# A change to a kernel

A Trainium2 kernel in Tile. Each change is traced through the code before it is run; then its result is given, and at the end why.

## The inputs

From the reference program:

~~~python
D_MODEL = 1024
BATCH = 1
SEQ = 128
DEPTH = 4
DEC_BATCH = 1
DEC_SEQ = 256
PAST_LEN = 128
GRID_W = 64
N_MIXERS = 3
N_LRU_LAYERS = (DEPTH + 2) // 3
N_SC_LAYERS = (DEPTH + 1) // 3
N_POOL_LAYERS = DEPTH // 3
D_RNN = D_MODEL
N_LRU_BLOCKS = 16
LRU_BLOCK = D_RNN // N_LRU_BLOCKS
LRU_CONV_W = 4
LRU_PAD_L = 2
LRU_PAD_R = 1
LRU_C = 8.0
SC_CONV_W = 3
POOL_WINDOWS = (2, 4, 8, 16)
N_POOL_GROUPS = 4
POOL_GROUP = D_MODEL // N_POOL_GROUPS
D_FF = 4 * D_MODEL
ALPHA = (2.0 * DEPTH) ** 0.25
BETA = (8.0 * DEPTH) ** -0.25
LN_EPS = 1e-5
kernel_name = 'hybrid_rglru_shortconv_pool_diffusion_step'
_drawn_inputs = setup_inputs
def setup_inputs(seed: int = 0) -> dict:
    key = jax.random.key(seed)
    ks = jax.random.split(key, 32)
    f32 = jnp.float32
    def nrm(k, shape, s):
        return jax.random.normal(k, shape, f32) * s
    u = jax.random.uniform(ks[20], (N_LRU_LAYERS, 2, D_RNN), f32, minval=0.9, maxval=0.999)
    sig = u ** (1.0 / LRU_C)
    lam = jnp.log(sig) - jnp.log1p(-sig)
    return {
        'x_prompt': nrm(ks[0], (BATCH, SEQ, D_MODEL), 1.0),
        'x_sample': nrm(ks[1], (DEC_BATCH, DEC_SEQ, D_MODEL), 1.0),
        'state_lru': nrm(ks[2], (DEC_BATCH, N_LRU_LAYERS, 2, D_RNN), 0.5),
        'c': nrm(ks[3], (DEC_BATCH, D_MODEL), 1.0),
        'c_ctx': nrm(ks[4], (D_MODEL,), 1.0),
        'w_mod': nrm(ks[5], (DEPTH, D_MODEL, 6 * D_MODEL), D_MODEL ** -0.5),
        'b_mod': nrm(ks[6], (DEPTH, 6 * D_MODEL), 0.02),
        'ln_g': 1.0 + nrm(ks[7], (DEPTH, 2, D_MODEL), 0.02),
        'ln_b': nrm(ks[8], (DEPTH, 2, D_MODEL), 0.02),
        'mlp_w1': nrm(ks[9], (DEPTH, D_MODEL, D_FF), D_MODEL ** -0.5),
        'mlp_b1': nrm(ks[10], (DEPTH, D_FF), 0.02),
        'mlp_w2': nrm(ks[11], (DEPTH, D_FF, D_MODEL), BETA * D_FF ** -0.5),
        'mlp_b2': nrm(ks[12], (DEPTH, D_MODEL), 0.02),
        'lru_w_in': nrm(ks[13], (N_LRU_LAYERS, D_MODEL, 2 * D_RNN), D_MODEL ** -0.5),
        'lru_conv_w': nrm(ks[14], (N_LRU_LAYERS, LRU_CONV_W, D_RNN), LRU_CONV_W ** -0.5),
        'lru_conv_b': nrm(ks[15], (N_LRU_LAYERS, D_RNN), 0.02),
        'lru_w_a': nrm(ks[16], (N_LRU_LAYERS, 2, N_LRU_BLOCKS, LRU_BLOCK, LRU_BLOCK), LRU_BLOCK ** -0.5),
        'lru_b_a': nrm(ks[17], (N_LRU_LAYERS, 2, D_RNN), 0.02),
        'lru_w_x': nrm(ks[18], (N_LRU_LAYERS, 2, N_LRU_BLOCKS, LRU_BLOCK, LRU_BLOCK), LRU_BLOCK ** -0.5),
        'lru_b_x': nrm(ks[19], (N_LRU_LAYERS, 2, D_RNN), 0.02),
        'lru_lambda': lam,
        'lru_w_out': nrm(ks[21], (N_LRU_LAYERS, D_RNN, D_MODEL), BETA * D_RNN ** -0.5),
        'sc_w_in': nrm(ks[22], (N_SC_LAYERS, D_MODEL, 3 * D_MODEL), D_MODEL ** -0.5),
        'sc_conv_w': nrm(ks[23], (N_SC_LAYERS, SC_CONV_W, D_MODEL), SC_CONV_W ** -0.5),
        'sc_w_out': nrm(ks[24], (N_SC_LAYERS, D_MODEL, D_MODEL), BETA * D_MODEL ** -0.5),
        'pool_w': nrm(ks[25], (N_POOL_LAYERS, N_POOL_GROUPS, POOL_GROUP, POOL_GROUP), BETA * POOL_GROUP ** -0.5),
        'pool_scale': 1.0 + nrm(ks[26], (N_POOL_LAYERS, D_MODEL), 0.1),
    }
def setup_inputs(seed=0):
    import zlib
    import numpy as np
    out = dict(_drawn_inputs(seed))
    spreads = {}
    factors = {'mlp_b1': 4.834, 'mlp_b2': 3.475, 'lru_b_a': 8.0, 'lru_b_x': 8.0, 'pool_scale': 3.84}
    for name, (base, spread) in spreads.items():
        noise = np.random.default_rng([zlib.crc32(name.encode()), seed]).standard_normal(out[name].shape)
        drawn = base * np.exp(spread * noise) if base else spread * noise
        out[name] = __import__('jax').numpy.asarray(drawn.astype(out[name].dtype))
    for name, factor in factors.items():
        out[name] = (out[name] * factor).astype(out[name].dtype)
    return out
~~~

## The kernel

This version passes the check below. Parts that the changes do not touch are left out, as marked.

~~~python
import heapq
import math
from contextlib import ExitStack
import numpy as np
import concourse.bass as bass
import concourse.tile as tile
from concourse import mybir
from concourse._compat import with_exitstack
F32 = mybir.dt.float32
F32R = mybir.dt.float32r
I32 = mybir.dt.int32
AF = mybir.ActivationFunctionType
ALU = mybir.AluOpType
P = 128
D = 1024
C = D // P
DEPTH = 4
TP = 128
TS = 256
T = TP + TS
DFF = 4 * D
ALPHA = (2.0 * DEPTH) ** 0.25
LN_EPS = 1e-5
GRID_W = 64
WINDOWS = (2, 4, 8, 16)
CONDS = ((0, TP), (TP, T))
LG = 388
LB = 392
LRU_SEG = ((0, TP, 0), (TP + 3, TP + 3 + TS, TP))
SCB = T + 3
PG = T + 8
PBUF = T + 24
BLK = 16
def ktouter(ms, kts):
    return [(k, m) for k in kts for m in ms]
def mouter(ms, kts):
    return [(k, m) for m in ms for k in kts]
# ... lines 38 to 41 left out
ORD_LIN = ktouter([8, 9, 0, 1], K8) + mouter([10, 11, 2, 3, 12, 13, 4, 5, 14, 15, 6, 7], K8)
ORD_LOUT = (
# ... lines 44 to 51 left out
SC_M = [m for c in range(8) for m in (8 + c, 16 + c, c)]
ORD_SCIN = ktouter(SC_M[:4], K8) + mouter(SC_M[4:], K8)
ORD_OUT = mouter(range(8), K8)
ORD_POOL = [(2 * g + k, 2 * g + m) for g in range(4) for m in range(2) for k in range(2)]
PCOLS = {}
_n = 0
for _name, _w in (
# ... lines 59 to 70 left out
    ("lam", 2 * C * 2),
    ("edge", 2 * C * 2 * 3),
    ("h0b", 2 * C),
    ("scw", C * 3),
    ("psc", C * 2),
):
    PCOLS[_name] = (_n, _n + _w)
    _n += _w
NPAR = _n
NEARLY = PCOLS["pos"][1]
RAW_BUFS = 4
W_BUFS = 4
@with_exitstack
def backbone_kernel(ctx, tc, xT, inv, par, wmod0, wmod, w1, w2, lin, lgate, lout, scin, scout, poolw, y_out, st_out):
    nc = tc.nc
    act, vec, gp, pe = nc.scalar, nc.vector, nc.gpsimd, nc.tensor
    const = ctx.enter_context(tc.tile_pool(name="const", bufs=1))
    rawp = ctx.enter_context(tc.tile_pool(name="rawp", bufs=RAW_BUFS))
    wp = ctx.enter_context(tc.tile_pool(name="wp", bufs=W_BUFS))
    hidp = ctx.enter_context(tc.tile_pool(name="hidp", bufs=16))
    hp = ctx.enter_context(tc.tile_pool(name="hp", bufs=8))
    tmpp = ctx.enter_context(tc.tile_pool(name="tmpp", bufs=9))
    psp = ctx.enter_context(tc.tile_pool(name="psp", bufs=7, space=bass.MemoryType.PSUM))
    psg = ctx.enter_context(tc.tile_pool(name="psg", bufs=1, space=bass.MemoryType.PSUM))
    uid = [0]
    def nm(s):
        uid[0] += 1
        return f"{s}_{uid[0]}"
    def acc():
        return psp.tile([P, 512], F32, tag="acc", name=nm("acc"))
    def tmp(n=T):
        return tmpp.tile([P, LB], F32, tag="tmp", name=nm("tmp"))[:, :n]
    def cst(n, name, dt=F32):
        return const.tile([P, n], dt, tag=name, name=name)
    items = []
    def X(fn):
        items.append(("x", fn))
    def G(ap, fn):
        items.append(("g", ap, fn))
    def W(ap, tiles):
        raw = ["raw", ap, (len(tiles) + 7) // 8]
        for i in range(0, len(tiles), 8):
            items.append(("w", raw, i // 8, tiles[i : i + 8]))
    def SPLIT(*ks):
        items.append(("s", ks))
    tickno = [0]
    heap = []
    seq = [0]
    def defer(n, fn):
        seq[0] += 1
        heapq.heappush(heap, (tickno[0] + n, seq[0], fn))
    def tick():
        tickno[0] += 1
        while heap and heap[0][0] <= tickno[0]:
            heapq.heappop(heap)[2]()
    def flush():
        while heap:
            heapq.heappop(heap)[2]()
    def mm3(ps, hi, lo, xs, first, last, lazy=None):
        xhi, xlo = xs
        pe.matmul(ps, lhsT=hi, rhs=xhi, start=first, stop=False)
        pe.matmul(ps, lhsT=lo, rhs=xhi, start=False, stop=False)
        late = lambda: pe.matmul(ps, lhsT=hi, rhs=xlo, start=False, stop=last)
        if lazy is None:
            late()
        else:
            lazy.append(late)
    def linear(blocks, order, rhs, n, done, kt, wide=0):
        open_ = {}
        lazy, fin = [], []
        def make(i, k, m):
            def f(hi, lo):
                if m not in open_:
                    open_[m] = [acc(), 0]
                ps, cnt = open_[m]
                mm3(ps[:, :n], hi, lo, rhs(k), cnt == 0, cnt == kt - 1, lazy if i < wide else None)
                open_[m][1] += 1
                if cnt == kt - 1:
                    del open_[m]
                    fin.append((m, ps))
                if i >= wide or i % 4 == 3:
                    for g in lazy:
                        g()
                    lazy.clear()
                    for a in fin:
                        done(*a)
                    fin.clear()
            return f
        for i in range(0, len(order), BLK):
            W(blocks[i // BLK], [make(i + t, k, m) for t, (k, m) in enumerate(order[i : i + BLK])])
    def split_hi_lo(src, hi, lo, on_lo=None):
        act.activation(hi, src, AF.Copy)
        (on_lo or vec).tensor_tensor(lo, src, hi.bitcast(F32), op=ALU.subtract)
    par_e = cst(NEARLY, "par_e")
    par_t = cst(NPAR, "par")
    def pv(name):
        a, b = PCOLS[name]
        return par_t[:, a:b]
    ones_s = cst(P, "ones_s")
    ones_m = cst(P, "ones_m")
    sil = const.tile([P, C, 32], F32, tag="sil", name="sil")
    sth = cst(C * 2, "sth")
    ag = cst(DEPTH * 2 * C * 2, "ag")
    ab = cst(DEPTH * 2 * C * 2, "ab")
# ... lines 175 to 181 left out
    ssb = cst(T, "ssb")
    lruA, lruB = cst(2 * LB, "lruA"), cst(2 * LB, "lruB")
    Xt = [cst(T, f"X{c}") for c in range(C)]
    modT = {}
    comb = {}
    def lnv(t, l, j):
        o = (l * 2 + j) * C * 2
        return t[:, o : o + C * 2]
    def col(t, c, k):
        i = 2 * c + k
        return t[:, i : i + 1]
    def lru_col(t, j, c, d):
        i = (j * C + c) * 2 + d
        return t[:, i : i + 1]
# ... lines 196 to 200 left out
        vec.tensor_scalar(sth, sth, 1.0, 0.5, op0=ALU.add, op1=ALU.mult)
# ... lines 202 to 220 left out
        vec.tensor_tensor(y, y, lam, op=ALU.max)
        vec.tensor_scalar(y, y, 85.0, -1.0, op0=ALU.min, op1=ALU.mult)
        vec.tensor_scalar(n, y, 1.4426950408889634, mag, op0=ALU.mult, op1=ALU.add)
# ... lines 224 to 229 left out
        vec.tensor_scalar(e.bitcast(I32), n.bitcast(I32), 23, None, op0=ALU.logical_shift_left)
        stt(e, q, 1.0, e, op0=ALU.add, op1=ALU.mult)
        vec.tensor_scalar(q, e, 2.0, None, op0=ALU.add)
        vec.reciprocal(q, q)
        vec.tensor_tensor(r, e, q, op=ALU.mult)
        vec.tensor_tensor(s2, r, r, op=ALU.mult)
# ... lines 236 to 242 left out
        vec.tensor_scalar(c8q, y, 2.0, None, op0=ALU.mult)
    gps = [None]
    def gemv(l, u):
        def chunk(k):
            def f(raw):
                if k == 0:
                    gps[0] = psg.tile([P, 512], F32, tag="g", name=nm("g"))
                for j in range(4):
                    pe.matmul(
                        gps[0][32 * j : 32 * j + 32, :],
                        lhsT=sil[:, k, :],
                        rhs=raw[:, 512 * j : 512 * j + 512],
                        start=(k == 0),
                        stop=(k == C - 1),
                        tile_position=(0, 32 * j),
                    )
                if k == C - 1:
                    finish(l, u)
            return f
        return [(wmod[l, u, k], chunk(k)) for k in range(C)]
    def finish(l, u):
        m = const.tile([P, 32], F32, tag=f"m{l % 2}{u}", name=f"m{l}{u}")
# ... lines 265 to 276 left out
        def ct(s):
            return const.tile([P, n2], F32, tag=f"{s}{l % 2}", name=f"{s}{l}")
# ... lines 279 to 307 left out
    first_mod = const.tile([P, 32], F32, tag="m00", name="m00")
    first_ps = [None]
    def gemv_first(h):
        def chunk(k):
            def f(raw):
                if k == 0:
                    first_ps[0] = acc()
                for i in range(2):
                    for j in range(4):
                        pe.matmul(
                            first_ps[0][32 * j : 32 * j + 32, :256],
                            lhsT=sil[:, 2 * k + i, :],
                            rhs=raw[:, 1024 * i + 256 * j : 1024 * i + 256 * j + 256],
                            start=(k == 0 and i == 0),
                            stop=(k == 3 and i == 1),
                            tile_position=(0, 32 * j),
                        )
                if k == 3:
                    t = tmp(256)
                    vec.transpose(t, first_ps[0][:, :256])
                    sel = lambda x: x.rearrange("p (s c k) -> p s c k", s=2, k=2)[:, :, 4 * h : 4 * h + 4, :]
                    o = PCOLS["bmod0"][0]
                    vec.tensor_tensor(
                        sel(first_mod),
                        t.rearrange("p (s c k) -> p s c k", s=2, k=32)[:, :, :, 0:2],
                        sel(par_e[:, o : o + 32]),
                        op=ALU.add,
                    )
                    one = first_mod[:, 16 + 8 * h : 24 + 8 * h]
                    vec.tensor_scalar(one, one, 1.0, None, op0=ALU.add)
            return f
        return [(wmod0[h, k], chunk(k)) for k in range(4)]
    gq = []
    for l in range(DEPTH):
        for u in range(3):
            if l or u:
                gq.extend(gemv(l, u))
    gpos = [0]
    def GV(n):
        for _ in range(n):
            if gpos[0] < len(gq):
                G(*gq[gpos[0]])
                gpos[0] += 1
    def spread(start, n):
        n = min(n, len(gq) - gpos[0])
        body = items[start:]
        del items[start:]
        at = [(i + 1) * len(body) // (n + 1) for i in range(n)]
        for i, it in enumerate(body):
            while at and at[0] <= i:
                at.pop(0)
                GV(1)
            items.append(it)
        GV(len(at))
    hcur = {}
    def resid(c, ps, g, segs=((0, TP, 0), (TP, T, TP))):
        for k, (a, b, o) in enumerate(segs):
            n = b - a
            vec.scalar_tensor_tensor(
                Xt[c][:, o : o + n], ps[:, a:b], col(g, c, k), Xt[c][:, o : o + n], op0=ALU.mult, op1=ALU.add
            )
    def ln_evac(idx, segs=((0, TP, 0), (TP, T, TP)), s2eng=None):
        sq = {}
        held = []
        s2eng = s2eng or gp
        def done(c, ps):
            resid(c, ps, comb["g", idx], segs)
            if c == 0:
                def shift():
                    pss = acc()
                    pe.matmul(pss[:, :T], lhsT=ones_s, rhs=Xt[0], start=True, stop=True)
                    act.activation(ssb, pss[:, :T], AF.Copy)
                    for i in range(C):
                        gp.tensor_tensor(Xt[i], Xt[i], ssb, op=ALU.subtract)
                    sq[0] = tmp()
                    act.activation(sq[0], Xt[0], AF.Square)
                    for i in held:
                        stat(i)
                    held.clear()
                defer(3, shift)
            elif 0 in sq:
                stat(c)
            else:
                held.append(c)
        def stat(c):
            sq[c] = tmp()
            act.activation(sq[c], Xt[c], AF.Square)
            if c == 1:
                gp.tensor_tensor(s1t, Xt[0], Xt[1], op=ALU.add)
                s2eng.tensor_tensor(s2t, sq[0], sq[1], op=ALU.add)
            elif c < 7:
                gp.tensor_tensor(s1t, s1t, Xt[c], op=ALU.add)
                s2eng.tensor_tensor(s2t, s2t, sq[c], op=ALU.add)
            else:
                hcur["sq7"] = sq[7]
        return done
    def ln_tail(idx, dst, n_pre=2, n_post=4):
        GV(n_pre)
        def stats():
            m1, m2 = acc(), acc()
            hcur["m"] = (m1, m2)
            pe.matmul(m1[:, :T], lhsT=ones_m, rhs=s1t, start=True, stop=False)
            pe.matmul(m2[:, :T], lhsT=ones_m, rhs=s2t, start=True, stop=False)
            pe.matmul(m1[:, :T], lhsT=ones_m, rhs=Xt[7], start=False, stop=True)
            pe.matmul(m2[:, :T], lhsT=ones_m, rhs=hcur["sq7"], start=False, stop=True)
        X(stats)
        GV(n_post)
        def tail():
            m1, m2 = (t[:, :T] for t in hcur["m"])
            msq, v, y0, w, r = tmp(), tmp(), tmp(), tmp(), tmp()
            def cen(c):
                vec.tensor_tensor(Xt[c], Xt[c], m1, op=ALU.subtract)
            act.activation(msq, m1, AF.Square)
            cen(0)
            vec.scalar_tensor_tensor(v, m2, LN_EPS, msq, op0=ALU.add, op1=ALU.subtract)
            act.activation(y0, v, AF.Abs_reciprocal_sqrt)
            cen(1)
            vec.tensor_tensor(w, v, y0, op=ALU.mult)
            vec.scalar_tensor_tensor(w, w, -0.5, y0, op0=ALU.mult, op1=ALU.mult)
            vec.scalar_tensor_tensor(r, w, 1.5, y0, op0=ALU.add, op1=ALU.mult)
            fin = None
            for c in range(C):
                vec.tensor_tensor(Xt[c], Xt[c], r, op=ALU.mult)
                nxt = dst(c)
                if 1 < c + 2 < C:
                    cen(c + 2)
                if fin:
                    fin()
                fin = nxt
            fin()
        X(tail)
    def mod_h(c, src, gg, bb, out, offs=((0, TP), (TP, T)), on_vec=False):
        for k, (a, b) in enumerate(CONDS):
            o = offs[k][0]
            if on_vec:
                vec.tensor_scalar(
                    out[:, o : o + b - a], src[:, a:b], col(gg, c, k), col(bb, c, k), op0=ALU.mult, op1=ALU.add
                )
            else:
                act.activation(
                    out[:, o : o + b - a], src[:, a:b], AF.Identity, bias=col(bb, c, k), scale=col(gg, c, k)
                )
    def new_h(c, h):
        t = hp.tile([P, 2 * T], F32R, tag="h", name=nm("h"))
        hcur[c] = (t[:, :T], t[:, T:])
        act.activation(t[:, :T], h, AF.Copy)
        return lambda: vec.tensor_tensor(t[:, T:], h, t[:, :T].bitcast(F32), op=ALU.subtract)
    def to_h(idx, kind):
        def dst(c):
            gg, bb = comb["h", idx]
            if kind == "pool":
                mod_h(c, Xt[c], gg, bb, pool_buf[c], offs=((8, 0), (16 + TP, 0)))
                fin = pool_stage(c)
            else:
                h = tmp()
                mod_h(c, Xt[c], gg, bb, h, on_vec=(c == 0))
                fin = new_h(c, h)
            l, j = divmod(idx - 1, 2)
            g = lnv(ag, l, j)
            if j == 0:
                xb = comb["xb", idx]
                for k, (a, b) in enumerate(CONDS):
                    gp.tensor_scalar(
                        Xt[c][:, a:b], Xt[c][:, a:b], col(g, c, k), col(xb, c, k), op0=ALU.mult, op1=ALU.add
                    )
            else:
                xb = lnv(ab, l, j)
                gp.tensor_scalar(Xt[c], Xt[c], col(g, c, 0), col(xb, c, 0), op0=ALU.mult, op1=ALU.add)
            return fin
        return dst
    def final_y(c):
        g, b = lnv(pv("lng"), DEPTH - 1, 1), lnv(pv("lnb"), DEPTH - 1, 1)
        act.activation(Xt[c], Xt[c], AF.Identity, bias=col(b, c, 0), scale=col(g, c, 0))
        nc.sync.dma_start(y_out[c], Xt[c])
        return lambda: None
    hrhs = lambda k: hcur[k]
    hid = {}
    def hslot(m, n=T):
        t = hidp.tile([P, 2 * LB], F32R, tag="hid", name=nm("hid"))
        hid[m] = (t[:, :n], t[:, n : 2 * n])
        return hid[m]
    def hraw():
        return hidp.tile([P, 2 * LB], F32, tag="hid", name=nm("hidf"))
    hidrhs = lambda k: hid[k % 16]
    def mlp(l, ng=0):
        start = len(items)
        def up(m, ps):
            i = PCOLS["b1"][0] + l * 32 + m
            r, q = tmp(), tmp()
            hi, lo = hslot(m % 16)
            act.activation(r, ps[:, :T], AF.Relu, bias=par_t[:, i : i + 1])
            act.activation(hi, r, AF.Square)
            vec.tensor_tensor(q, r, r, op=ALU.mult)
            vec.tensor_tensor(lo, q, hi.bitcast(F32), op=ALU.subtract)
        def down0(m, ps):
            resid(m, ps, comb["g", 2 * l + 1])
        linear([w1[l, i] for i in range(8)], ORD_W1A, hrhs, T, up, 8, wide=32)
        linear([w2[l, i] for i in range(8)], ORD_W2[0], hidrhs, T, down0, 16)
        linear([w1[l, 8 + i] for i in range(8)], ORD_W1B, hrhs, T, up, 8)
        linear([w2[l, 8 + i] for i in range(8)], ORD_W2[1], hidrhs, T, ln_evac(2 * l + 1), 16)
        spread(start, ng)
    def lru(l, j, ng):
        S = {}
        ring = [0]
        def alloc():
            S["y"] = [hslot(c) for c in range(C)]
            S["ring"] = [hraw() for _ in range(8)] + [lruA, lruB]
            S["rec"] = [const.tile([P, LB], F32, tag=f"rec{i}", name=nm("rec")) for i in range(2)]
            for t in S["rec"]:
                gp.memset(t[:, 0:2], 0.0)
                gp.memset(t[:, 130:133], 0.0)
                gp.memset(t[:, 389:391], 0.0)
        def buf():
            ring[0] += 1
            return S["ring"][ring[0] % len(S["ring"])][:, : 2 * LG]
        def rec_done(c, ps):
# ... lines 524 to 526 left out
            xc = const.tile([P, LG], F32, tag=f"xc{c % 4}", name=nm("xc"))
# ... lines 528 to 538 left out
            t = const.tile([P, 2 * LG], F32R, tag=f"xs{c % 3}", name=nm("xs"))
# ... lines 540 to 547 left out
        def gates(g):
            def make(i):
                c, d, k = 2 * g + i // 4, (i // 2) % 2, i % 2
                def f(hi, lo):
                    if i % 4 == 0:
                        S["tr", c], S["ti", c] = buf(), buf()
                    ps = acc()[:, :LG]
                    mm3(ps, hi, lo, S["xs", c], True, True)
                    dst = S[("tr", "ti")[k], c][:, d * LG : (d + 1) * LG]
                    act.activation(dst, ps, AF.Tanh, scale=0.5, bias=lru_col((bah, bxh)[k], j, c, d))
                    if i == 7:
                        chain(g)
                return f
            W(lgate[j, g], [make(i) for i in range(8)])
# ... lines 562 to 581 left out
            def s_sqrt(c):
                act.activation(S["tau", c], S["tau", c], AF.Sqrt, scale=0.25)
                gp.tensor_tensor(S["ti", c], S["ti", c], S["tau", c], op=ALU.mult)
# ... lines 585 to 612 left out
            def s_y(c):
                gg = S["gg", c]
                vec.scalar_tensor_tensor(gg, gg, 0.5, S["hs", c], op0=ALU.mult, op1=ALU.mult)
                hi, lo = S["y"][c]
                split_hi_lo(gg, hi, lo)
# ... lines 618 to 629 left out
        def gate_done(c, ps):
            ps = ps[:, :T]
            q, t = tmp(), tmp()
            gg = const.tile([P, T], F32, tag=f"gg{c % 4}", name=nm("gg"))
# ... lines 634 to 636 left out
            def poly():
                vec.tensor_scalar(q, q, k0 * 0.044715, k0, op0=ALU.mult, op1=ALU.add)
                vec.tensor_tensor(q, q, ps, op=ALU.mult)
# ... lines 640 to 642 left out
        def in_done(m, ps):
            (rec_done if m >= 8 else gate_done)(m % 8, ps)
        def cut(n):
            out = part[: n]
            del part[:n]
            items.extend(out)
        X(alloc)
        start = len(items)
        linear([lin[j, i] for i in range(8)], ORD_LIN, hrhs, T, in_done, 8, wide=32)
        part = items[start:]
        del items[start:]
        cut(5)
        gates(0)
# ... lines 656 to 660 left out
        gates(3)
        spread(start + 4, ng)
        linear([lout[j, i] for i in range(4)], ORD_LOUT, lambda k: S["y"][k], T, ln_evac(2 * l, s2eng=vec), 8)
    def short_conv(l, ng=0):
        start = len(items)
        S = {}
        def alloc():
            S["y"] = [hslot(c) for c in range(C)]
            S["buf"] = [hraw() for _ in range(2)]
            S["cv"] = [hraw() for _ in range(2)]
            for t in S["buf"]:
                gp.memset(t[:, 0:1], 0.0)
                gp.memset(t[:, 129:130], 0.0)
                gp.memset(t[:, 386:387], 0.0)
        X(alloc)
        def done(m, ps):
            kind, c = divmod(m, 8)
            ps = ps[:, :T]
            buf, cv = S["buf"][c % 2], S["cv"][c % 2]
            if kind == 1:
                t = tmp()
                S["c", c] = t
                act.activation(t, ps, AF.Copy)
            elif kind == 2:
                t = S["c", c]
                for a, b, o in ((0, TP, 1), (TP, T, 2)):
                    vec.tensor_tensor(buf[:, a + o : b + o], t[:, a:b], ps[:, a:b], op=ALU.mult)
                w = PCOLS["scw"][0] + c * 3
                n = T + 1
                vec.tensor_scalar(cv[:, :n], buf[:, 0:n], par_t[:, w : w + 1], None, op0=ALU.mult)
                for k in range(1, 3):
                    vec.scalar_tensor_tensor(
                        cv[:, :n], buf[:, k : k + n], par_t[:, w + k : w + k + 1], cv[:, :n], op0=ALU.mult, op1=ALU.add
                    )
            else:
                t = tmp()
                for a, b, o in ((0, TP, 0), (TP, T, 1)):
                    vec.tensor_tensor(t[:, a:b], cv[:, a + o : b + o], ps[:, a:b], op=ALU.mult)
                hi, lo = S["y"][c]
                split_hi_lo(t, hi, lo)
        linear([scin[i] for i in range(12)], ORD_SCIN, hrhs, T, done, 8, wide=32)
        linear([scout[i] for i in range(4)], ORD_OUT, lambda k: S["y"][k], T, ln_evac(2 * l), 8)
        spread(start, ng)
    pool_buf = {}
    pinv = {}
    pool_w = []
    wi = [0]
    def pool_alloc():
        t = hraw()
        pinv["a"] = t
        t2 = hraw()
        pinv["b"] = t2
        pool_w[:] = [hraw() for _ in range(2)]
        nc.sync.dma_start(t, inv[:, : 2 * LB])
        nc.sync.dma_start(t2, inv[:, 2 * LB :])
        for c in range(C):
            b = hraw()
            pool_buf[c] = b[:, :PBUF]
            gp.memset(b[:, 0:8], 0.0)
            gp.memset(b[:, 8 + TP : 16 + TP], 0.0)
            gp.memset(b[:, PBUF - 8 : PBUF], 0.0)
    def pool_stage(c):
        g = c // 2
        win = WINDOWS[g]
        b = pool_buf[c]
        t = b
        n = PBUF
        w = 1
        while w < win:
            n -= w
            t2 = pool_w[wi[0] % 2]
            wi[0] += 1
            vec.tensor_tensor(t2[:, :n], t[:, :n], t[:, w : w + n], op=ALU.add)
            t = t2
            w *= 2
        o = 8 - win // 2
        iv = pinv["ab"[g // 2]][:, (g % 2) * LB : (g % 2 + 1) * LB]
        dd = tmp(PG)
        vec.tensor_tensor(dd, t[:, o : o + PG], iv, op=ALU.mult)
        vec.tensor_tensor(dd, dd, b[:, 8 : 8 + PG], op=ALU.subtract)
        hh = hp.tile([P, 2 * LB], F32R, tag="h", name=nm("h"))
        hcur[c] = (hh[:, :PG], hh[:, LB : LB + PG])
        act.activation(hh[:, :PG], dd, AF.Copy)
        return lambda: vec.tensor_tensor(
            hh[:, LB : LB + PG], dd, hh[:, :PG].bitcast(F32), op=ALU.subtract
        )
    def pool_mix(l):
        linear(
            [poolw],
            ORD_POOL,
            hrhs,
            PG,
            ln_evac(2 * l, segs=((0, TP, 0), (TP + 8, PG, TP)), s2eng=vec),
            2,
        )
    def first(h):
        p0 = PCOLS["pos"][0]
        view = lambda c: Xt[c][:, TP:].rearrange("p (r w) -> p r w", w=GRID_W)
        shp = [P, TS // GRID_W, GRID_W]
        fin = None
        for c in range(4 * h, 4 * h + 4):
            if h == 0:
                e = par_e[:, p0 + 4 * c : p0 + 4 * c + 4].unsqueeze(2)
            else:
                o = p0 + 16 + GRID_W * (c - 4)
                e = par_e[:, o : o + GRID_W].unsqueeze(1)
            vec.tensor_tensor(view(c), view(c), e.to_broadcast(shp), op=ALU.add)
        for c in range(4 * h, 4 * h + 4):
            t = tmp()
            mod_h(c, Xt[c], first_mod[:, 16:], first_mod[:, :16], t, on_vec=(c % 4 == 0))
            f = new_h(c, t)
            if fin:
                fin()
            fin = f
            gp.tensor_scalar(Xt[c], Xt[c], ALPHA, None, op0=ALU.mult)
        fin()
    def loads(*cs):
        for c in cs:
            nc.sync.dma_start(Xt[c], xT[c])
    for h in range(2):
# ... lines 781 to 785 left out
        else:
            G(*g[0])
            X(lambda: loads(*range(4, 8)))
            X(lambda: nc.sync.dma_start(par_t, par))
        for q in g[1:]:
            G(*q)
        X(lambda h=h: first(h))
        SPLIT(*((0, 1), (2, 3, 4))[h])
        if h == 0:
            head = len(items)
    X(setup_late)
    tail0 = len(items)
    lru(0, 0, 16)
    move = [it for it in items[tail0:] if it[0] != "x"][:2]
    for it in move:
        items.remove(it)
    items[head:head] = move
    ln_tail(1, to_h(1, "mm"))
    mlp(0, 2)
    ln_tail(2, to_h(2, "mm"))
    short_conv(1, 10)
    ln_tail(3, to_h(3, "mm"))
    mlp(1, 12)
    X(pool_alloc)
    ln_tail(4, to_h(4, "pool"))
    pool_mix(2)
    ln_tail(5, to_h(5, "mm"))
    mlp(2, 2)
    ln_tail(6, to_h(6, "mm"))
    lru(3, 1, 10)
    ln_tail(7, to_h(7, "mm"))
    mlp(3)
    ln_tail(8, final_y)
    X(lambda: nc.sync.dma_start(st_out, st))
    LEAD = W_BUFS - 1
    halves = [it for it in items if it[0] == "w"]
    index = {id(it): k for k, it in enumerate(halves)}
    auto = 2
    order = []
    def want(k):
        if k < len(halves) and halves[k][2] == 0:
            order.append(halves[k][1])
    for it in items:
        if it[0] == "g":
            order.append(it)
# ... lines 831 to 835 left out
    raws = {}
    dptr = [0]
    def issue():
        if dptr[0] < len(order):
            it = order[dptr[0]]
            dptr[0] += 1
            t = rawp.tile([P, BLK * P], F32, tag="raw", name=nm("raw"))
            ap = it[1]
            nc.sync.dma_start(t[:, : ap.shape[-1]], ap)
            raws[id(it)] = t
    wt = {}
    split_done = set()
    def split_a(k):
        _, raw, i, _ = halves[k]
        hi = wp.tile([P, 1024], F32R, tag="whi", name=nm("whi"))
        lo = wp.tile([P, 1024], F32R, tag="wlo", name=nm("wlo"))
        wt[k] = (hi, lo)
        act.activation(hi, raws[id(raw)][:, i * 1024 : (i + 1) * 1024], AF.Copy)
    def split_b(k):
        _, raw, i, _ = halves[k]
        hi, lo = wt[k]
        vec.tensor_tensor(lo, raws[id(raw)][:, i * 1024 : (i + 1) * 1024], hi.bitcast(F32), op=ALU.subtract)
        split_done.add(k)
        if i + 1 == raw[2]:
            del raws[id(raw)]
            issue()
    if True:
        started = False
        for it in items:
            if it[0] == "x":
                it[1]()
                if not started:
                    for _ in range(RAW_BUFS):
                        issue()
                    started = True
            elif it[0] == "g":
                it[2](raws.pop(id(it)))
                issue()
                tick()
            elif it[0] == "s":
                for k in it[1]:
                    split_a(k)
                    split_b(k)
            else:
                k = index[id(it)]
                if k not in split_done:
                    raise RuntimeError("split order")
                if k >= auto and k + LEAD < len(halves):
                    defer(2, lambda kk=k + LEAD: split_a(kk))
                    defer(4, lambda kk=k + LEAD: split_b(kk))
                hi, lo = wt[k]
                for i, f in enumerate(it[3]):
                    s = slice(i * P, (i + 1) * P)
                    f(hi[:, s], lo[:, s])
                    tick()
        flush()
def _pack(w, order):
    k, m = w.shape
    t = w.reshape(k // P, P, m // P, P)
    kk = np.array([o[0] for o in order])
    mm = np.array([o[1] for o in order])
    a = t[kk, :, mm, :].reshape(len(order) // BLK, BLK, P, P)
    return np.ascontiguousarray(a.transpose(0, 2, 1, 3).reshape(len(order) // BLK, P, BLK * P))
def _fm(a):
    a = np.asarray(a)
    return np.moveaxis(a.reshape(a.shape[:-1] + (a.shape[-1] // P, P)), -1, 0)
def _dup(a):
    return np.repeat(a[..., None], 2, axis=-1)
def _flat(a):
    return np.ascontiguousarray(a).reshape(P, -1)
def _pos_embed():
    nf = D // 4
    freq = np.exp(np.float32(-math.log(10000.0)) * np.arange(nf, dtype=np.float32) / np.float32(nf))
    out = []
    for n in (TS // GRID_W, GRID_W):
        ang = np.arange(n).astype(np.float32)[:, None] * freq
        e = np.concatenate([np.sin(ang), np.cos(ang)], axis=-1).astype(np.float32)
        out.append(_fm(e).transpose(0, 2, 1).reshape(P, -1))
    return np.concatenate(out, axis=1)
def _inv_counts():
    out = np.zeros((4, LB), np.float32)
    for g, w in enumerate(WINDOWS):
        for n, o in ((TP, 0), (TS, TP + 8)):
            t = np.arange(n)
            cnt = np.clip(t + w - w // 2, 0, n) - np.clip(t - w // 2, 0, n)
            out[g, o : o + n] = np.float32(1.0) / cnt.astype(np.float32)
    return np.ascontiguousarray(np.broadcast_to(out.reshape(1, -1), (P, 4 * LB)))
def _layout(i):
    a = {k: np.asarray(v) for k, v in i.items()}
    f = np.float32
    r = {}
    x = np.concatenate([a["x_prompt"][0], a["x_sample"][0]], axis=0)
    r["xT"] = np.ascontiguousarray(x.T).reshape(C, P, T)
    r["inv"] = _inv_counts()
    par = np.zeros((P, NPAR), f)
    def put(name, v):
        s, e = PCOLS[name]
        par[:, s:e] = _flat(v)
    put("cond", np.stack([_fm(a["c_ctx"]), _fm(a["c"][0])], axis=-1))
    put("bmod", _dup(_fm(a["b_mod"])))
    put("bmod0", _dup(_fm(a["b_mod"][0, : 2 * D])))
    put("pos", _pos_embed())
    put("lng", _dup(_fm(a["ln_g"])))
    put("lnb", _dup(_fm(a["ln_b"])))
    put("b1", _fm(a["mlp_b1"]))
    put("b2", _dup(_fm(a["mlp_b2"])))
    put("cw", _fm(a["lru_conv_w"]).transpose(0, 1, 3, 2))
    put("cb", _fm(a["lru_conv_b"]))
    put("ba", _fm(a["lru_b_a"]).transpose(0, 1, 3, 2))
    put("bx", _fm(a["lru_b_x"]).transpose(0, 1, 3, 2))
    put("lam", _fm(a["lru_lambda"]).transpose(0, 1, 3, 2))
    s0 = _fm(a["state_lru"][0])
    edge = np.zeros((P, 2, C, 2, 3), f)
    edge[:, :, :, 0, 2] = s0[:, :, 0, :]
    put("edge", edge)
    put("h0b", s0[:, :, 1, :])
    put("scw", _fm(a["sc_conv_w"][0]).transpose(0, 2, 1))
    put("psc", _dup(_fm(a["pool_scale"][0])))
    r["par"] = par
    wm = a["w_mod"].reshape(DEPTH, C, P, 3, 2, C, 4, 32).transpose(0, 3, 1, 2, 6, 4, 5, 7)
    r["wmod"] = np.ascontiguousarray(wm).reshape(DEPTH, 3, C, P, 2048)
    w0 = wm[0, 0].reshape(4, 2, P, 4, 2, 2, 4, 32).transpose(5, 0, 2, 1, 3, 4, 6, 7)
    r["wmod0"] = np.ascontiguousarray(w0).reshape(2, 4, P, 2048)
    r["w1"] = np.stack([_pack(w, ORD_W1A + ORD_W1B) for w in a["mlp_w1"]])
    r["w2"] = np.stack([_pack(w, ORD_W2[0] + ORD_W2[1]) for w in a["mlp_w2"]])
    r["lin"] = np.stack([_pack(w, ORD_LIN) for w in a["lru_w_in"]])
    lg = np.zeros((2, 4, P, 2, 2, 2, P), f)
    for q, name in enumerate(("lru_w_a", "lru_w_x")):
        w = a[name].reshape(2, 2, 4, 2, 2, 64, 64)
        for b in range(2):
            lg[:, :, b * 64 : b * 64 + 64, :, :, q, b * 64 : b * 64 + 64] = w[:, :, :, :, b].transpose(0, 2, 4, 3, 1, 5)
    r["lgate"] = lg.reshape(2, 4, P, 1024)
    r["lout"] = np.stack([_pack(w, ORD_LOUT) for w in a["lru_w_out"]])
    r["scin"] = _pack(a["sc_w_in"][0], ORD_SCIN)
    r["scout"] = _pack(a["sc_w_out"][0], ORD_OUT)
    pw = np.zeros((D, D), f)
    for g in range(4):
        pw[g * 256 : g * 256 + 256, g * 256 : g * 256 + 256] = a["pool_w"][0, g]
    r["poolw"] = _pack(pw, ORD_POOL)[0]
    return r
_INS = ["xT", "inv", "par", "wmod0", "wmod", "w1", "w2", "lin", "lgate", "lout", "scin", "scout", "poolw"]
def _build(arrays):
    import concourse.bacc as _bacc
    nc = _bacc.Bacc("TRN2", target_bir_lowering=False, num_devices=1, dynamic_dma_scratch_size=1024)
    args = [
        nc.dram_tensor(f"in_{n}", arrays[f"in_{n}"].shape, F32, kind="ExternalInput").ap() for n in _INS
    ]
    args.append(nc.dram_tensor("out_y", (C, P, T), F32, kind="ExternalOutput").ap())
    args.append(nc.dram_tensor("out_st", (P, 32), F32, kind="ExternalOutput").ap())
    with tile.TileContext(nc) as tc:
        backbone_kernel(tc, *args)
    return nc
def kernel(**inputs):
# ... lines 989 to 1001 left out
~~~

## The check

Each version is built for the chip and then run in the instruction-level simulator with its race detector on. The run must end, and the outputs must be finite and agree with the reference within bounds. A version can fail by a data race, a semaphore race, a deadlock, NaN or inf, wrong values, a read of memory that it has not written, or a refusal by the build. The simulator fills memory that was never written with NaN and refuses most reads of bytes that still belong to an earlier tile. Tile gives a tile its slot at its first write; tiles of one tag take their slots in the order in which the code first writes them, while other ready work may be reordered; a deadlock over slots is found when the kernel is built.

## Change 1, to the kernel above

~~~diff
--- before.py
+++ after.py
@@ -73,6 +73,7 @@
     ("h0b", 2 * C),
     ("scw", C * 3),
     ("psc", C * 2),
+    ("pedge", 64),
 ):
     PCOLS[_name] = (_n, _n + _w)
     _n += _w
@@ -81,14 +82,14 @@
 RAW_BUFS = 4
 W_BUFS = 4
 @with_exitstack
-def backbone_kernel(ctx, tc, xT, inv, par, wmod0, wmod, w1, w2, lin, lgate, lout, scin, scout, poolw, y_out, st_out):
+def backbone_kernel(ctx, tc, xT, par, wmod0, wmod, w1, w2, lin, lgate, lout, scin, scout, poolw, y_out, st_out):
     nc = tc.nc
     act, vec, gp, pe = nc.scalar, nc.vector, nc.gpsimd, nc.tensor
     const = ctx.enter_context(tc.tile_pool(name="const", bufs=1))
     rawp = ctx.enter_context(tc.tile_pool(name="rawp", bufs=RAW_BUFS))
     wp = ctx.enter_context(tc.tile_pool(name="wp", bufs=W_BUFS))
     hidp = ctx.enter_context(tc.tile_pool(name="hidp", bufs=16))
-    hp = ctx.enter_context(tc.tile_pool(name="hp", bufs=8))
+    hp = ctx.enter_context(tc.tile_pool(name="hp", bufs=1))
     tmpp = ctx.enter_context(tc.tile_pool(name="tmpp", bufs=9))
     psp = ctx.enter_context(tc.tile_pool(name="psp", bufs=7, space=bass.MemoryType.PSUM))
     psg = ctx.enter_context(tc.tile_pool(name="psg", bufs=1, space=bass.MemoryType.PSUM))
@@ -135,11 +136,13 @@
             late()
         else:
             lazy.append(late)
-    def linear(blocks, order, rhs, n, done, kt, wide=0):
+    def linear(blocks, order, rhs, n, done, kt, wide=0, before=None):
         open_ = {}
         lazy, fin = [], []
         def make(i, k, m):
             def f(hi, lo):
+                if before:
+                    before(i)
                 if m not in open_:
                     open_[m] = [acc(), 0]
                 ps, cnt = open_[m]
@@ -348,6 +351,10 @@
             if gpos[0] < len(gq):
                 G(*gq[gpos[0]])
                 gpos[0] += 1
+    def parking(back):
+        fetch, use = park()
+        items.insert(len(items) - back, ("x", fetch))
+        return use
     def spread(start, n):
         n = min(n, len(gq) - gpos[0])
         body = items[start:]
@@ -366,7 +373,7 @@
             vec.scalar_tensor_tensor(
                 Xt[c][:, o : o + n], ps[:, a:b], col(g, c, k), Xt[c][:, o : o + n], op0=ALU.mult, op1=ALU.add
             )
-    def ln_evac(idx, segs=((0, TP, 0), (TP, T, TP)), s2eng=None):
+    def ln_evac(idx, segs=((0, TP, 0), (TP, T, TP)), s2eng=None, late=False):
         sq = {}
         held = []
         s2eng = s2eng or gp
@@ -377,7 +384,7 @@
                     pss = acc()
                     pe.matmul(pss[:, :T], lhsT=ones_s, rhs=Xt[0], start=True, stop=True)
                     act.activation(ssb, pss[:, :T], AF.Copy)
-                    for i in range(C):
+                    for i in range(1 if late else C):
                         gp.tensor_tensor(Xt[i], Xt[i], ssb, op=ALU.subtract)
                     sq[0] = tmp()
                     act.activation(sq[0], Xt[0], AF.Square)
@@ -390,6 +397,8 @@
             else:
                 held.append(c)
         def stat(c):
+            if late:
+                (vec if c == 7 else gp).tensor_tensor(Xt[c], Xt[c], ssb, op=ALU.subtract)
             sq[c] = tmp()
             act.activation(sq[c], Xt[c], AF.Square)
             if c == 1:
@@ -401,8 +410,7 @@
             else:
                 hcur["sq7"] = sq[7]
         return done
-    def ln_tail(idx, dst, n_pre=2, n_post=4):
-        GV(n_pre)
+    def ln_tail(idx, dst, parked=None, ng=4, lazy=False):
         def stats():
             m1, m2 = acc(), acc()
             hcur["m"] = (m1, m2)
@@ -411,30 +419,37 @@
             pe.matmul(m1[:, :T], lhsT=ones_m, rhs=Xt[7], start=False, stop=True)
             pe.matmul(m2[:, :T], lhsT=ones_m, rhs=hcur["sq7"], start=False, stop=True)
         X(stats)
-        GV(n_post)
+        if parked:
+            X(parked)
+        GV(ng)
         def tail():
             m1, m2 = (t[:, :T] for t in hcur["m"])
             msq, v, y0, w, r = tmp(), tmp(), tmp(), tmp(), tmp()
             def cen(c):
                 vec.tensor_tensor(Xt[c], Xt[c], m1, op=ALU.subtract)
             act.activation(msq, m1, AF.Square)
-            cen(0)
             vec.scalar_tensor_tensor(v, m2, LN_EPS, msq, op0=ALU.add, op1=ALU.subtract)
             act.activation(y0, v, AF.Abs_reciprocal_sqrt)
+            cen(0)
             cen(1)
             vec.tensor_tensor(w, v, y0, op=ALU.mult)
             vec.scalar_tensor_tensor(w, w, -0.5, y0, op0=ALU.mult, op1=ALU.mult)
             vec.scalar_tensor_tensor(r, w, 1.5, y0, op0=ALU.add, op1=ALU.mult)
-            fin = None
-            for c in range(C):
+            hold = [None]
+            def chunk(c):
                 vec.tensor_tensor(Xt[c], Xt[c], r, op=ALU.mult)
                 nxt = dst(c)
                 if 1 < c + 2 < C:
                     cen(c + 2)
-                if fin:
-                    fin()
-                fin = nxt
-            fin()
+                if hold[0]:
+                    hold[0]()
+                hold[0] = nxt
+                if c == C - 1:
+                    nxt()
+            hcur["chunk"] = chunk
+            if not lazy:
+                for c in range(C):
+                    chunk(c)
         X(tail)
     def mod_h(c, src, gg, bb, out, offs=((0, TP), (TP, T)), on_vec=False):
         for k, (a, b) in enumerate(CONDS):
@@ -447,11 +462,31 @@
                 act.activation(
                     out[:, o : o + b - a], src[:, a:b], AF.Identity, bias=col(bb, c, k), scale=col(gg, c, k)
                 )
-    def new_h(c, h):
-        t = hp.tile([P, 2 * T], F32R, tag="h", name=nm("h"))
-        hcur[c] = (t[:, :T], t[:, T:])
-        act.activation(t[:, :T], h, AF.Copy)
-        return lambda: vec.tensor_tensor(t[:, T:], h, t[:, :T].bitcast(F32), op=ALU.subtract)
+    def h_pair(c, n):
+        if c == 0:
+            hcur["t"] = hp.tile([P, C * 2 * LB], F32R, tag="h", name=nm("h"))
+        t = hcur["t"][:, c * 2 * LB : (c + 1) * 2 * LB]
+        hcur[c] = (t[:, :n], t[:, LB : LB + n])
+        return hcur[c]
+    def new_h(c, h, n=T, lo_eng=None):
+        hi, lo = h_pair(c, n)
+        act.activation(hi, h, AF.Copy)
+        return lambda: (lo_eng or vec).tensor_tensor(lo, h, hi.bitcast(F32), op=ALU.subtract)
+    def park(n=3):
+        todo = gq[gpos[0] : gpos[0] + n]
+        gpos[0] += len(todo)
+        def fetch():
+            t = hp.tile([P, C * 2 * LB], F32, tag="h", name=nm("park"))
+            for i, q in enumerate(todo):
+                v = t[:, i * BLK * P : (i + 1) * BLK * P]
+                nc.sync.dma_start(v, q[0])
+                parked.append((q[1], v))
+        def use():
+            for f, v in parked:
+                f(v)
+            parked.clear()
+        parked = []
+        return fetch, use
     def to_h(idx, kind):
         def dst(c):
             gg, bb = comb["h", idx]
@@ -506,6 +541,7 @@
         linear([w1[l, 8 + i] for i in range(8)], ORD_W1B, hrhs, T, up, 8)
         linear([w2[l, 8 + i] for i in range(8)], ORD_W2[1], hidrhs, T, ln_evac(2 * l + 1), 16)
         spread(start, ng)
+        return parking(12)
     def lru(l, j, ng):
         S = {}
         ring = [0]
@@ -661,6 +697,7 @@
         gates(3)
         spread(start + 4, ng)
         linear([lout[j, i] for i in range(4)], ORD_LOUT, lambda k: S["y"][k], T, ln_evac(2 * l, s2eng=vec), 8)
+        return parking(6)
     def short_conv(l, ng=0):
         start = len(items)
         S = {}
@@ -701,18 +738,16 @@
         linear([scin[i] for i in range(12)], ORD_SCIN, hrhs, T, done, 8, wide=32)
         linear([scout[i] for i in range(4)], ORD_OUT, lambda k: S["y"][k], T, ln_evac(2 * l), 8)
         spread(start, ng)
+        return parking(6)
     pool_buf = {}
-    pinv = {}
-    pool_w = []
-    wi = [0]
+    pool_t = {}
     def pool_alloc():
-        t = hraw()
-        pinv["a"] = t
-        t2 = hraw()
-        pinv["b"] = t2
-        pool_w[:] = [hraw() for _ in range(2)]
-        nc.sync.dma_start(t, inv[:, : 2 * LB])
-        nc.sync.dma_start(t2, inv[:, 2 * LB :])
+        pool_t["one"] = hraw()
+        pool_t["cs"] = [hraw() for _ in range(2)]
+        pool_t["s"] = [hraw() for _ in range(2)]
+        gp.memset(pool_t["one"][:, :PBUF], 1.0)
+        for t in pool_t["cs"]:
+            gp.memset(t[:, 0:1], 0.0)
         for c in range(C):
             b = hraw()
             pool_buf[c] = b[:, :PBUF]
@@ -723,36 +758,40 @@
         g = c // 2
         win = WINDOWS[g]
         b = pool_buf[c]
-        t = b
-        n = PBUF
-        w = 1
-        while w < win:
-            n -= w
-            t2 = pool_w[wi[0] % 2]
-            wi[0] += 1
-            vec.tensor_tensor(t2[:, :n], t[:, :n], t[:, w : w + n], op=ALU.add)
-            t = t2
-            w *= 2
+        s, cs = pool_t["s"][c % 2], pool_t["cs"][c % 2]
         o = 8 - win // 2
-        iv = pinv["ab"[g // 2]][:, (g % 2) * LB : (g % 2 + 1) * LB]
-        dd = tmp(PG)
-        vec.tensor_tensor(dd, t[:, o : o + PG], iv, op=ALU.mult)
-        vec.tensor_tensor(dd, dd, b[:, 8 : 8 + PG], op=ALU.subtract)
-        hh = hp.tile([P, 2 * LB], F32R, tag="h", name=nm("h"))
-        hcur[c] = (hh[:, :PG], hh[:, LB : LB + PG])
-        act.activation(hh[:, :PG], dd, AF.Copy)
-        return lambda: vec.tensor_tensor(
-            hh[:, LB : LB + PG], dd, hh[:, :PG].bitcast(F32), op=ALU.subtract
+        if win == 2:
+            vec.tensor_tensor(s[:, :PG], b[:, o : o + PG], b[:, o + 1 : o + 1 + PG], op=ALU.add)
+        elif win == 4:
+            n = PBUF - 1
+            vec.tensor_tensor(cs[:, 1 : 1 + n], b[:, :n], b[:, 1 : 1 + n], op=ALU.add)
+            vec.tensor_tensor(s[:, :PG], cs[:, 1 + o : 1 + o + PG], cs[:, 3 + o : 3 + o + PG], op=ALU.add)
+        else:
+            vec.tensor_tensor_scan(
+                cs[:, 1 : 1 + PBUF], pool_t["one"][:, :PBUF], b, 0.0, op0=ALU.mult, op1=ALU.add
+            )
+            vec.tensor_tensor(s[:, :PG], cs[:, o + win : o + win + PG], cs[:, o : o + PG], op=ALU.subtract)
+        e0 = PCOLS["pedge"][0] + 16 * g
+        edge = par_t[:, e0 : e0 + 16].rearrange("p (a b) -> p a b", b=8)
+        for at, step in ((0, TP - 8), (TP + 8, TS - 8)):
+            v = s[:, at : at + 2 * step].rearrange("p (a b) -> p a b", b=step)[:, :, 0:8]
+            vec.tensor_tensor(v, v, edge, op=ALU.mult)
+        vec.scalar_tensor_tensor(
+            s[:, :PG], s[:, :PG], 1.0 / win, b[:, 8 : 8 + PG], op0=ALU.mult, op1=ALU.subtract
         )
-    def pool_mix(l):
+        return new_h(c, s[:, :PG], PG, lo_eng=gp)
+    def pool_mix(l, ng):
+        start = len(items)
         linear(
             [poolw],
             ORD_POOL,
             hrhs,
             PG,
-            ln_evac(2 * l, segs=((0, TP, 0), (TP + 8, PG, TP)), s2eng=vec),
+            ln_evac(2 * l, segs=((0, TP, 0), (TP + 8, PG, TP)), s2eng=vec, late=True),
             2,
+            before=lambda i: [hcur["chunk"](2 * (i // 4) + q) for q in range(2)] if i % 4 == 0 else None,
         )
+        spread(start, ng)
     def first(h):
         p0 = PCOLS["pos"][0]
         view = lambda c: Xt[c][:, TP:].rearrange("p (r w) -> p r w", w=GRID_W)
@@ -795,27 +834,27 @@
             head = len(items)
     X(setup_late)
     tail0 = len(items)
-    lru(0, 0, 16)
+    use = lru(0, 0, 20)
     move = [it for it in items[tail0:] if it[0] != "x"][:2]
     for it in move:
         items.remove(it)
     items[head:head] = move
-    ln_tail(1, to_h(1, "mm"))
-    mlp(0, 2)
-    ln_tail(2, to_h(2, "mm"))
-    short_conv(1, 10)
-    ln_tail(3, to_h(3, "mm"))
-    mlp(1, 12)
+    ln_tail(1, to_h(1, "mm"), use)
+    use = mlp(0, 0)
+    ln_tail(2, to_h(2, "mm"), use)
+    use = short_conv(1, 6)
+    ln_tail(3, to_h(3, "mm"), use)
+    use = mlp(1, 5)
     X(pool_alloc)
-    ln_tail(4, to_h(4, "pool"))
-    pool_mix(2)
+    ln_tail(4, to_h(4, "pool"), use, lazy=True)
+    pool_mix(2, 5)
     ln_tail(5, to_h(5, "mm"))
-    mlp(2, 2)
-    ln_tail(6, to_h(6, "mm"))
-    lru(3, 1, 10)
-    ln_tail(7, to_h(7, "mm"))
-    mlp(3)
-    ln_tail(8, final_y)
+    use = mlp(2, 4)
+    ln_tail(6, to_h(6, "mm"), use)
+    use = lru(3, 1, 9)
+    ln_tail(7, to_h(7, "mm"), use)
+    use = mlp(3)
+    ln_tail(8, final_y, use)
     X(lambda: nc.sync.dma_start(st_out, st))
     LEAD = W_BUFS - 1
     halves = [it for it in items if it[0] == "w"]
@@ -859,36 +898,35 @@
         if i + 1 == raw[2]:
             del raws[id(raw)]
             issue()
-    if True:
-        started = False
-        for it in items:
-            if it[0] == "x":
-                it[1]()
-                if not started:
-                    for _ in range(RAW_BUFS):
-                        issue()
-                    started = True
-            elif it[0] == "g":
-                it[2](raws.pop(id(it)))
-                issue()
+    started = False
+    for it in items:
+        if it[0] == "x":
+            it[1]()
+            if not started:
+                for _ in range(RAW_BUFS):
+                    issue()
+                started = True
+        elif it[0] == "g":
+            it[2](raws.pop(id(it)))
+            issue()
+            tick()
+        elif it[0] == "s":
+            for k in it[1]:
+                split_a(k)
+                split_b(k)
+        else:
+            k = index[id(it)]
+            if k not in split_done:
+                raise RuntimeError("split order")
+            if k >= auto and k + LEAD < len(halves):
+                defer(2, lambda kk=k + LEAD: split_a(kk))
+                defer(4, lambda kk=k + LEAD: split_b(kk))
+            hi, lo = wt[k]
+            for i, f in enumerate(it[3]):
+                s = slice(i * P, (i + 1) * P)
+                f(hi[:, s], lo[:, s])
                 tick()
-            elif it[0] == "s":
-                for k in it[1]:
-                    split_a(k)
-                    split_b(k)
-            else:
-                k = index[id(it)]
-                if k not in split_done:
-                    raise RuntimeError("split order")
-                if k >= auto and k + LEAD < len(halves):
-                    defer(2, lambda kk=k + LEAD: split_a(kk))
-                    defer(4, lambda kk=k + LEAD: split_b(kk))
-                hi, lo = wt[k]
-                for i, f in enumerate(it[3]):
-                    s = slice(i * P, (i + 1) * P)
-                    f(hi[:, s], lo[:, s])
-                    tick()
-        flush()
+    flush()
 def _pack(w, order):
     k, m = w.shape
     t = w.reshape(k // P, P, m // P, P)
@@ -912,21 +950,20 @@
         e = np.concatenate([np.sin(ang), np.cos(ang)], axis=-1).astype(np.float32)
         out.append(_fm(e).transpose(0, 2, 1).reshape(P, -1))
     return np.concatenate(out, axis=1)
-def _inv_counts():
-    out = np.zeros((4, LB), np.float32)
+def _pool_edges():
+    out = np.ones((4, 2, 8), np.float32)
     for g, w in enumerate(WINDOWS):
-        for n, o in ((TP, 0), (TS, TP + 8)):
-            t = np.arange(n)
-            cnt = np.clip(t + w - w // 2, 0, n) - np.clip(t - w // 2, 0, n)
-            out[g, o : o + n] = np.float32(1.0) / cnt.astype(np.float32)
-    return np.ascontiguousarray(np.broadcast_to(out.reshape(1, -1), (P, 4 * LB)))
+        t = np.arange(TP)
+        cnt = np.clip(t + w - w // 2, 0, TP) - np.clip(t - w // 2, 0, TP)
+        f = np.float32(w) / cnt.astype(np.float32)
+        out[g, 0], out[g, 1] = f[:8], f[-8:]
+    return np.ascontiguousarray(np.broadcast_to(out.reshape(1, -1), (P, 64)))
 def _layout(i):
     a = {k: np.asarray(v) for k, v in i.items()}
     f = np.float32
     r = {}
     x = np.concatenate([a["x_prompt"][0], a["x_sample"][0]], axis=0)
     r["xT"] = np.ascontiguousarray(x.T).reshape(C, P, T)
-    r["inv"] = _inv_counts()
     par = np.zeros((P, NPAR), f)
     def put(name, v):
         s, e = PCOLS[name]
@@ -951,6 +988,7 @@
     put("h0b", s0[:, :, 1, :])
     put("scw", _fm(a["sc_conv_w"][0]).transpose(0, 2, 1))
     put("psc", _dup(_fm(a["pool_scale"][0])))
+    put("pedge", _pool_edges())
     r["par"] = par
     wm = a["w_mod"].reshape(DEPTH, C, P, 3, 2, C, 4, 32).transpose(0, 3, 1, 2, 6, 4, 5, 7)
     r["wmod"] = np.ascontiguousarray(wm).reshape(DEPTH, 3, C, P, 2048)
@@ -973,7 +1011,7 @@
         pw[g * 256 : g * 256 + 256, g * 256 : g * 256 + 256] = a["pool_w"][0, g]
     r["poolw"] = _pack(pw, ORD_POOL)[0]
     return r
-_INS = ["xT", "inv", "par", "wmod0", "wmod", "w1", "w2", "lin", "lgate", "lout", "scin", "scout", "poolw"]
+_INS = ["xT", "par", "wmod0", "wmod", "w1", "w2", "lin", "lgate", "lout", "scin", "scout", "poolw"]
 def _build(arrays):
     import concourse.bacc as _bacc
     nc = _bacc.Bacc("TRN2", target_bir_lowering=False, num_devices=1, dynamic_dma_scratch_size=1024)
~~~

### Trace

1. The diff, hunk by hunk.
 - `PCOLS` gains `("pedge", 64)` as its last entry. The `inv` input goes.
 - `hp` changes from `bufs=8` to `bufs=1` and now carries one `[P, C * 2 * LB]` tile.
 - `linear` gains `before`, called with the order index.
 - `parking`/`park` load three gemv chunks into a tile of tag "h". They are inserted 12 or 6 items before the end.
 - `ln_evac` gains `late`.
 - `ln_tail` loses its first GV, gains `parked` and `lazy`, and its chunk loop becomes `chunk(c)` with `hold`. `cen(0)` moves.
 - `new_h` uses `h_pair`.
 - `pool_alloc`, `pool_stage` and `pool_mix` are rewritten with scan, edge factors, `lo_eng=gp` and `before`.
 - The calls get new GV counts.
 - The main loop is only dedented. The host side replaces `_inv_counts` with `_pool_edges`.

2. Space. Old "h": 8 slots of 784 × 4 = 3136 B make 25088 B. New: one slot of 8 × 784 × 4 = 25088 B. Equal. `par_t` grows 256 B. `pedge` follows "psc", so `NEARLY = PCOLS["pos"][1]` does not move. The park tile needs 3 × 2048 = 6144 columns of 6272, so it fits.

3. Does a park fetch take the single "h" slot while `hrhs` is still to be read? `mlp` has 64 halves, of which the last 16 are `w2` blocks reading `hidrhs`. Twelve items from the end is at or after half 52, past the last `w1` half at 47. For `lru`, the last 8 halves are `lout` and read `S["y"]`; six from the end is inside them. `short_conv` ends in 8 `scout` halves, also reading `S["y"]`. Every reader of the old h therefore stands before the fetch, and `X(parked)` consumes the park before `tail` writes the next h. The slot dependencies all point backwards.

4. Gemv order and counts. `gq` has 11 × 8 = 88 chunks. After lru0: 20, park 23, tail 27. mlp0: 27, 30, 34. short_conv: 40, 43, 47. mlp1: 52, 55, 59. pool_mix: 64. ln_tail(5): 68. mlp2: 72, 75, 79. lru3: 88.
 The thresholds by position in `gq` are (1,2) at 40, (2,0) at 48, (2,1) at 56, (2,2) at 64, (3,0) at 72 and (3,1) at 80. Taking pair u as mod rows 2u and 2u+1, each is reached before its consumer: 40 before tail 3, 52 before tail 4, 59 before the pool residual, 64 before tail 5. `finish` is partly left out, so the names it sets are not checked further. The last two parks have an empty `todo`, so their tiles are never written and claim no slot by the rule for first writes.

5. `pool_stage` shapes. `PBUF` = 408, `PG` = 392. For win 16, o = 0: the scan writes cs columns 1..408 and the difference reads 16..407 and 0..391. Column 0 is zeroed by the memset. For win 4, n = 407, and columns 3 + 6 .. 400 of cs are read, all written. The edge views hit columns 0–7 and 120–127, then 136–143 and 384–391, which are the ends of both sequences. Slices reach column 631 of 784, but the `0:8` selection touches only written ones. Thirteen `hid` tiles fit in 16 slots. GpSimd's new `lo` subtraction has SBUF operands only; the Trainium skill's PSUM page bars that engine from PSUM, and none is used here.

6. `late`. `done(0)` defers `shift`, which subtracts `ssb` from `Xt[0]` only. Each `stat(c)` then subtracts for its own c after its residual. `done(0)` runs at i = 1 and the shift fires after i = 3. `done(1)` at i = 3 is held, then handled by `for i in held: stat(i)`. Each chunk gets exactly one subtraction, also c = 7 on VectorE. This arithmetic holds.

7. Lazy chunks against the matmuls that use them. `before` runs at i = 0, 4, 8, 12, giving chunks (0,1), (2,3), (4,5), (6,7). `ORD_POOL` begins (k, m) = (0,0), (1,0), (0,1), (1,1), then (2,2), (3,2). At i = 0, are both halves of h for k = 0 and k = 1 complete?
 - `chunk(0)`: `nxt = dst(0)`. Through `pool_stage`, `new_h` issues `act.activation(hi, h, AF.Copy)` and returns a lambda that alone writes `lo`. `hold[0]` is None, so no held `lo` runs; `hold[0] = nxt` stores lo 0.
 - `chunk(1)`: `dst(1)` writes hi 1. `hold[0]()` writes lo 0. Then `hold[0] = nxt` stores lo 1.
 - `if c == C - 1: nxt()` is false for c = 1.
 So after `before(0)` lo 1 has not been issued.

8. Does anything delay the reader? At i = 1, `rhs(1)` is `hcur[1]`, already the new pair set by `h_pair`. `pool_mix` passes no `wide`, so `lazy if i < wide else None` gives None and `late()` is immediate: `pe.matmul(ps, lhsT=hi, rhs=xlo, start=False, stop=last)`. It reads `t[:, LB : LB + n]` of chunk 1, tile columns 784 + 392 = 1176 to 1567. The only write of those columns under this tile is the stored lambda, which runs inside `chunk(2)` at i = 4, after the reads at i = 1 and i = 3.
 Tile derives dependencies from the order of the traced accesses, so the later subtraction becomes a write after read and cannot serve as the producer.

9. What lies in those bytes? The "h" slot last belonged to the park tile of mlp1, whose three 2048-column loads cover columns 0..6143. Columns 1176..1567 hold gemv weights of the earlier tile, and the new tile never wrote them. The checker refuses such a read. The pattern repeats at middle trips: chunk 3's lo is read at i = 5 and issued at i = 8; chunk 5's at i = 9 and issued at i = 12. The last trip is sound, since `chunk(7)` calls its own `nxt()`.

10. Do the non-lazy tails share the fault? There all eight chunks run in one `X(tail)` and `chunk(7)` flushes lo 6 and lo 7 before any matmul. They are complete. PSUM in pool_mix: m1 and m2 stay live, and four outputs plus `pss` make seven, within `bufs=7`; m1's last read is `cen(7)` in `chunk(5)`, before the next `acc()` at i = 8. No slot cycle is seen.

11. Weighing. Parking, counts, space, edges and late centring all close. The missing flush at each pair boundary in lazy mode is certain on every schedule: the low half of every odd chunk but the last is read before its write, over bytes left by the park tile. The forecast is a refused read of memory not written by its tile, first met at the second matmul position of `pool_mix`. Wrong values would be the milder form of the same fault.

Verdict before the run: it reads memory that it has not written, or goes out of bounds (chance of passing: 4 in 100).

### Result

The version read memory that it had not written, or went out of bounds.

~~~text
RuntimeError: Attempt to read data for sbuf tensor h_1154_7927 (id: 1008) accessed memory that's potentially conflicting with
  - park_1085_7436 (line 479, id: 945)
~~~

## Trying a fix

Steps 7 to 9 found this fault: `h_1154_7927` (id 1008) is the pool h tile, and `park_1085_7436` (line 479, id 945) held its slot earlier. A repair must issue each pair's second `lo` before its matmuls; `chunk` covers all the pairs.

~~~diff
--- before.py
+++ after.py
@@ -445,6 +445,7 @@
                     hold[0]()
                 hold[0] = nxt
-                if c == C - 1:
+                if c == C - 1 or (lazy and c % 2 == 1):
                     nxt()
+                    hold[0] = None
             hcur["chunk"] = chunk
             if not lazy:
~~~

In lazy mode chunks 1, 3, 5 and 7 now issue their own `lo` inside `before`, ahead of the pair's four positions, and the cleared `hold[0]` prevents a repeat. The other tails keep their order. No tile or slot is added, and `s[c % 2]` is still read before its next write. The remaining risk is a fault that the refusal hid: scan rounding, the edge factors, or the partly printed `finish`. The printed arithmetic closes, so a pass is likely. Chance of passing: 87 in 100.

The patched version passed the check.

The run confirms that issuing the odd `lo` inside `chunk` ends the refused read and that no other fault stops the check; it was not run on a chip. The patch cures the fault. It gives up only the deferral of chunks 1, 3 and 5 past their own matmuls, which was the fault. By the code, running the held `lo` and clearing `hold[0]` at the end of each `before` call in `pool_mix` would also serve (not run).

## Why change 1 failed

Tile takes its dependencies from the order in which accesses are traced, so a write that is traced after its reader can only wait for that reader. In the kernel before the change, all eight chunks and the closing `fin()` were traced before any pool matmul.

A chip would be harmed: by the code the matmul is issued before the subtraction, so it would multiply gemv weights in place of the low half (not run).

The trace in hindsight. The forecast was right, by the real cause. Steps 7 to 9 decided it, and they hold. The message settles that the bytes had belonged to a park tile, but not which chunk's read was refused; that it was chunk 1 rests on the code. Step 4 rested on the partly left-out `finish` for which rows each u sets, and said so. Its claim that the two empty parks take no slot fits the pass, since the patched version still makes those tiles without writing them. Step 10 wrongly counted `m2` as live in `pool_mix`: its last read is the one that writes `v` in `tail`. The count of seven is therefore only an upper bound, and nothing turns on it.

To carry over. When a software-pipelined loop that defers its last action by one iteration is cut into pieces called between consumers, check at each cut that a deferred write is issued before the first consumer that reads its bytes, not only at the final iteration.
